# A change to a kernel

A Trainium2 kernel in Tile. Each change is traced through the code before it is run; then its result is given, and at the end why.

## The inputs

From the reference program:

~~~python
D_MODEL = 1024
BATCH = 1
SEQ = 256
DEPTH = 2
N_A = DEPTH // 2
N_B = DEPTH - N_A
CONV_WIDTH = 31
N_HEADS = 8
HEAD_DIM = 64
V_DIM = 2 * HEAD_DIM
QK_WIDTH = 2 * N_HEADS * HEAD_DIM
V_WIDTH = N_HEADS * V_DIM
N_BUCKETS = 32
MAX_DISTANCE = 128
Q_BLOCK = 128
N_EXPERTS = 16
N_GROUPS = 4
EXPERTS_PER_GROUP = N_EXPERTS // N_GROUPS
TOP_K = 2
D_EXPERT = 512
ALPHA = (2.0 * DEPTH) ** 0.25
BETA = (8.0 * DEPTH) ** -0.25
LN_EPS = 1e-5
DEPTH_2 = 1
N_META = 16
SSD_HEAD_DIM = 64
SSD_INNER = D_MODEL
SSD_HEADS = SSD_INNER // SSD_HEAD_DIM
SSD_GROUPS = 2
SSD_STATE = 128
SSD_CONV = 4
CHUNK = 128
SB_HEAD_DIM = 64
SB_WIDTH = D_MODEL
SB_HEADS = SB_WIDTH // SB_HEAD_DIM
MIX_WIDTH = SSD_INNER + SB_WIDTH
D_FF = 256 * ((8 * D_MODEL // 3 + 255) // 256)
FFN_CONV = 3
EPS = 1e-6
XBC_WIDTH = SSD_INNER + 2 * SSD_GROUPS * SSD_STATE
OFF_Z = 0
OFF_XBC = OFF_Z + SSD_INNER
OFF_DT = OFF_XBC + XBC_WIDTH
OFF_Q = OFF_DT + SSD_HEADS
OFF_K = OFF_Q + SB_WIDTH
OFF_V = OFF_K + SB_WIDTH
def setup_inputs(seed=0):
    out = dict(first_inputs(seed))
    for name, value in second_inputs(seed + 1).items():
        if name != "x":
            out[name + "_2"] = value
    return out
def setup_inputs(seed=0):
    import zlib
    import numpy as np
    out = dict(_drawn_inputs(seed))
    spreads = {}
    factors = {'b_subln_g': 2.852, 'ssd_conv_b_2': 6.832, 'ffn_conv_b_2': 8.0}
    for name, (base, spread) in spreads.items():
        noise = np.random.default_rng([zlib.crc32(name.encode()), seed]).standard_normal(out[name].shape)
        drawn = base * np.exp(spread * noise) if base else spread * noise
        out[name] = __import__('jax').numpy.asarray(drawn.astype(out[name].dtype))
    for name, factor in factors.items():
        out[name] = (out[name] * factor).astype(out[name].dtype)
    return out
~~~

## The kernel

This version passes the check below. Parts that the changes do not touch are left out, as marked.

~~~python
import math
from contextlib import ExitStack
import ml_dtypes
import numpy as np
import concourse.bass as bass
import concourse.tile as tile
from concourse import mybir
F32 = mybir.dt.float32
FR = mybir.dt.float32r
BF16 = mybir.dt.bfloat16
I32 = mybir.dt.int32
AF = mybir.ActivationFunctionType
ALU = mybir.AluOpType
AX = mybir.AxisListType
P = 128
D = 1024
KT = D // P
T = 256
TB = T // P
# ... lines 20 to 24 left out
NE = 16
# ... lines 26 to 46 left out
TAPS = 4
# ... lines 48 to 55 left out
COLS = {
    "a": [("b_pw1", 16), ("w_dw", KT * CW), ("b_dw", KT), ("a_g", KT), ("a_b", KT)],
    "m": [("subln_g", 1), ("mix_g0", KT), ("mix_b0", KT), ("ffn_g0", KT), ("ffn_b0", KT), ("mix_g1", KT), ("mix_b1", KT),
          ("router_w", KT * NE), ("groups", NE)],
# ... lines 60 to 62 left out
COL_AT = {}
# ... lines 64 to 68 left out
ROWS = [("b_pw2", D), ("mix_g0", D), ("mix_b0", D), ("ffn_g0", D), ("ffn_b0", D), ("mix_g1", D), ("mix_b1", D),
        ("ffn_post", D), ("router_b", NE), ("dt_bias", 16), ("a_log", 16), ("lam", 256)]
ROW_AT = {}
# ... lines 72 to 76 left out
def shape_constants():
# ... lines 78 to 81 left out
    return {
        "m": {"ident": np.eye(P), "iota": np.broadcast_to(1 + np.arange(CAP), (P, CAP)), "tie": np.broadcast_to(tie.reshape(1, 16), (P, 16))},
# ... lines 84 to 104 left out
CST, CST_AT = {}, {}
# ... lines 106 to 114 left out
def pack(I):
# ... lines 116 to 144 left out
    c["router_w"] = g["router_w"].reshape(KT, P, NE).transpose(1, 0, 2).reshape(P, -1)
    c["groups"] = (np.arange(P)[:, None] % 32 == np.arange(NE)[None, :]).astype(np.float32)
# ... lines 147 to 174 left out
    for l in range(DEPTH):
        us = []
        for p in range(NE // 2):
# ... lines 178 to 198 left out
class Net:
    LAG = LAGS[0]
    def __init__(self, tc, I, out, dbg=None):
        self.tc = tc
        self.nc = tc.nc
        self.I = I
# ... lines 205 to 208 left out
        self.live = []
# ... lines 210 to 214 left out
        self.held = {}
# ... lines 216 to 221 left out
        self.held[name] = pool.tile(list(src.shape), BF16 if name[-1] == "b" else F32, name=name)
        dma(self.held[name], src)
    def col(self, name, j=0, n=1):
        g, at = COL_AT[name]
        return self.held[f"cols_{g}"][:, at + j:at + j + n]
    def cst(self, name):
        g, at, n = CST_AT[name]
        return self.held[f"cst_{g}"][:, at:at + n]
    def row(self, name, pool, tag, late=False):
        at, n = ROW_AT[name]
        t = pool.tile([P, n], F32, tag=tag, name=f"row_{name}")
        src = self.I["rows"]
        (self.load if late else self.nc.scalar.dma_start)(t, bass.AP(tensor=src.tensor, offset=src.offset + at, ap=[[0, P], [1, n]]))
# ... lines 235 to 237 left out
    def bank(self, name):
        return self.ps.tile([P, 512], F32, tag="ps", name=name)
    def pool(self, ctx, name, bufs, side="right", **k):
        return ctx.enter_context(self.tc.tile_pool(name=name, bufs=bufs, side=side, reuse_waits="tile", **k))
    def order(self, phases):
        plan = []
        add = lambda nm, *ix: plan.extend((nm, i, s) for i in ix for s in range(2))
# ... lines 245 to 267 left out
        t = self.rings[ring].tile([P, 1024], F32, tag="unit", name=f"u_{nm}_{i}_{s}")
# ... lines 269 to 294 left out
    def after(self, ins, prev):
        self.tc.add_manual_dep(ins.ins, prev.ins.name, mybir.DependencyInfo(mybir.DependencyClass.NoSync, mybir.DependencyReason.DATA), reason="order")
        return ins
    def expect(self, label, prev, engines=(mybir.EngineType.PE,)):
        self.tc.mark_branch_hint_location(label, "LikelyTaken", engines)
        ends = [b.instructions[-1] for b in self.tc._region_blocks() if len(b.instructions)]
        hint, = [i for i in ends if isinstance(i, mybir.BassTileBranchHintPlaceholder)]
        self.tc.add_manual_dep(hint, prev.ins.name, mybir.DependencyInfo(mybir.DependencyClass.NoSync, mybir.DependencyReason.DATA), reason="order")
# ... lines 303 to 306 left out
    def warm(self, n):
        pw = self.bank("warm")
        for _ in range(n):
            m = self.nc.tensor.matmul(pw, self.warm_b, self.warm_b[:, 0:1].to_broadcast([P, 512]), start=True, stop=True)
            self.tc.keep_in_program_order(m)
    def split_half(self, w, s, lo=None, pin=None):
        nc = self.nc
        w = w[s]
        h = self.wsp.tile([P, 1024], FR, tag="wh", name="wh")
        l = self.wsp.tile([P, 1024], FR, tag="wl", name="wl")
# ... lines 317 to 321 left out
        if lo == "both":
            for eng, c in ((nc.vector, slice(0, 512)), (nc.gpsimd, slice(512, 1024))):
                eng.tensor_tensor(l[:, c], w[:, c], h[:, c].bitcast(F32), ALU.subtract)
        else:
            eng.tensor_tensor(l, w, h.bitcast(F32), ALU.subtract)
# ... lines 327 to 367 left out
    def normalize(self, src, dst, name, table=None):
        nc = self.nc
        mv = self.tiny.tile([P, TB, 2], F32, tag="bnmv", name=f"mv_{name}")
        for tb in range(TB):
# ... lines 372 to 382 left out
        for tb in range(TB):
            c = slice(tb, tb + 1)
            nc.vector.tensor_scalar(dst[tb][:, :512], src[tb][0], mv[:, tb, 0:1], r[:, c], op0=ALU.subtract, op1=ALU.mult)
# ... lines 386 to 388 left out
    def to_fm(self, src, evac, name):
        nc = self.nc
        for i in range(KT // 2):
            bank = self.bank(f"fm_{name}{i}").rearrange("p (j t) -> p j t", j=2)
            for tb in range(TB):
                for j in range(2):
                    nc.tensor.transpose(bank[:, j, tb * P:(tb + 1) * P], src[tb][:, (2 * i + j) * P:(2 * i + j + 1) * P], self.ident)
# ... lines 396 to 458 left out
    def inject(self, name):
        xs = [self.act.tile([P, D], F32, tag=f"xacc{tb}", name=f"inj_{name}{tb}") for tb in range(TB)]
        for tb in range(TB):
# ... lines 462 to 466 left out
    def first_loads(self, between=lambda: None):
# ... lines 468 to 476 left out
        self.ident = self.cst("ident")
        self.rbias = self.row("router_b", self.const, "router_b")
    def rel_bias(self, pool):
# ... lines 480 to 489 left out
        nc.scalar.dma_start(self.vecd, vec.unsqueeze(1).to_broadcast([NH, P, 384]))
# ... lines 491 to 498 left out
    def phase_a(self, late, early, c3):
# ... lines 500 to 503 left out
        xh = a.tile([P, KT, T], FR, tag="ah", name="xh")
        xl = a.tile([P, KT, T], FR, tag="al", name="xl")
# ... lines 506 to 511 left out
        for q in range(4):
            s = slice(2 * q, 2 * q + 2)
# ... lines 514 to 517 left out
            nc.vector.tensor_tensor(xl[:, s], xT[:, s], xh[:, s].bitcast(F32), ALU.subtract)
# ... lines 519 to 524 left out
        AT = [0] + [CONV_SHARED + i * CW for i in range(NPE - 1)]
        hph = e1.tile([P, NPE, PADW + T], FR, name="hph")
        hpl = e1.tile([P, NPE, PADW + T], FR, name="hpl")
        NW = AT[-1] + CW
        wch = e1.tile([P, NW], FR, name="wch")
        wcl = e1.tile([P, NW], F32, name="wcl")
        for at, j, n in ((0, CONV_PE[0], CONV_SHARED), (CONV_SHARED, CONV_PE[1], NW - CONV_SHARED)):
            taps = self.col("w_dw", j * CW, n)
            nc.gpsimd.tensor_copy(wch[:, at:at + n], taps)
            nc.gpsimd.tensor_tensor(wcl[:, at:at + n], taps, wch[:, at:at + n].bitcast(F32), ALU.subtract)
        def diags():
            n = 0
            for i in range(NPE):
                for k in range(0, taps_of(i), TAPS):
                    t = e4.tile([P, 2, TAPS, P], FR, tag="dg", name=f"dg{i}_{k}")
                    at, m = AT[i] + k, min(TAPS, taps_of(i) - k)
                    for s, w in enumerate((wch.bitcast(F32), wcl)):
                        if n < DIAGS or n % 2:
                            for q in range(m):
                                d = nc.scalar.activation(t[:, s, q], self.ident, AF.Copy, scale=w[:, at + q:at + q + 1])
                                if n == 0 and s == 0 and q == 0:
                                    self.tc.keep_in_program_order(d)
                        else:
                            nc.gpsimd.tensor_tensor(t[:, s, :m], self.ident.unsqueeze(1).to_broadcast([P, m, P]),
                                                    w[:, at:at + m].unsqueeze(2).to_broadcast([P, m, P]), ALU.mult)
                    n += 1
                    yield t
        def split_h(j):
            i = CONV_PE.index(j)
            nc.scalar.activation(hph[:, i], hp[:, j], AF.Copy)
            nc.gpsimd.tensor_tensor(hpl[:, i], hp[:, j], hph[:, i].bitcast(F32), ALU.subtract)
# ... lines 556 to 565 left out
        res = [self.act.tile([P, D], F32, tag=f"xacc{tb}", name=f"res{tb}") for tb in range(TB)]
        n = [self.act.tile([P, D], F32, tag=f"x{tb}", name=f"n{tb}") for tb in range(TB)]
        for j in range(KT):
# ... lines 569 to 580 left out
            sg = e2.tile([P, T], F32, tag="sg", name=f"sg{j}")
            nc.scalar.activation(sg, pb[:, 0], AF.Sigmoid, bias=self.col("b_pw1", KT + j))
            nc.vector.scalar_tensor_tensor(hp[:, j, PADW:], pb[:, 1], self.col("b_pw1", j), sg, op0=ALU.add, op1=ALU.mult)
# ... lines 584 to 587 left out
        for tb in range(TB):
            self.load(res[tb], self.I["x"][tb * P:(tb + 1) * P])
        for i, j in enumerate(CONV_PE):
            pc = self.bank(f"cv{j}")[:, :T]
            n_taps = taps_of(i)
            for c in range(0, n_taps, TAPS):
                t = dg.pop(0) if dg else next(dgs)
                for k in range(c, min(c + TAPS, n_taps)):
                    s = slice(k, k + T)
# ... lines 597 to 604 left out
        for tb in range(TB):
            halves.append([self.bank(f"ty{tb}{h}") for h in range(2)])
            for j in range(KT):
                nc.tensor.transpose(halves[tb][j // 4][:, j % 4 * P:(j % 4 + 1) * P], y[:, j, tb * P:(tb + 1) * P], self.ident)
# ... lines 609 to 613 left out
        sh = a.tile([P, KT, T], FR, tag="ah", name="sh")
        sl = a.tile([P, KT, T], FR, tag="al", name="sl")
        def evac(j, pt):
            s = a2.tile([P, T], F32, tag="sil", name=f"sil{j}")
            nc.scalar.activation(s, pt, AF.Silu, bias=self.col("a_b", j), scale=self.col("a_g", j))
            nc.vector.tensor_copy(sh[:, j], s)
            nc.vector.tensor_tensor(sl[:, j], s, sh[:, j].bitcast(F32), ALU.subtract)
        self.to_fm(n, evac, "s")
        for tb in range(TB):
# ... lines 623 to 630 left out
        self.open_ring(c3, "ring4", RING4)
        return res
    def proj_q(self, nm, units, ah, al, done, pp=None, lo=None):
        pp = pp or [[self.bank(f"{nm}_{tb}{nh}") for nh in range(2)] for tb in range(TB)]
        k0 = 0
        for u in units:
            w = self.unit(nm, u)
            hl = {}
            steps = [(kk, tb, nh) for kk in range(2) for tb in range(TB) for nh in range(2)]
            if u == KT // 2 - 1:
                steps.sort(key=lambda x: x[1:])
            for kk, tb, nh in steps:
                if kk not in hl:
                    hl[kk] = self.split_half(w, kk, lo=lo if not k0 else None)
                    k0 += 1
                wh, wl = hl[kk]
                k = 2 * u + kk
                s = slice(nh * 512, nh * 512 + 512)
                t = slice(tb * P, tb * P + P)
                self.mm3(pp[tb][nh], ah[:, k, t], al[:, k, t], wh[:, s], wl[:, s], k == 0, k == KT - 1)
                if k == KT - 1:
                    done(tb, nh, pp[tb][nh])
        return pp
    def mix_rows(self, l, late=True):
        return [self.row(f"mix_{c}{l}", self.yy, t, late) for c, t in (("g", "yh"), ("b", "yl"))]
    def moe(self, l, n, gname, bname, last_rings, rows):
        nc = self.nc
        with ExitStack() as ctx:
            b1 = self.pool(ctx, f"mb1_{l}", 1)
            b2 = self.pool(ctx, f"mb2_{l}", 2)
            self.LAG = LAGS[1]
            self.retire = {r: f"moe{l}" for r in last_rings}
            xacc = n
            xnh, xnl = [], []
            for tb in range(TB):
                xnh.append(self.act.tile([P, D], FR, tag=f"x{tb}", name=f"nh_{l}{tb}"))
                xnl.append(b1.tile([P, D], FR, tag=f"nl{tb}", name=f"nl_{l}{tb}"))
                nc.scalar.activation(xnh[tb], n[tb], AF.Copy)
            g_row, b_row = rows
            x1T = b1.tile([P, KT, T], F32, tag="xe", name=f"x1T{l}")
            def evac(j, pt):
                d = x1T[:, j]
                if j // 2 % 2 == 0:
                    nc.vector.tensor_scalar(d, pt, self.col(gname, j), self.col(bname, j), op0=ALU.mult, op1=ALU.add)
                else:
                    nc.scalar.activation(d, pt, AF.Identity, bias=self.col(bname, j), scale=self.col(gname, j))
            self.to_fm(n, evac, f"x1T{l}")
            lg = self.bank(f"lg{l}")
            for k in range(KT):
                r = slice(32 * (k % 4), 32 * (k % 4) + 32)
                nc.tensor.matmul(lg[r, :T], self.col("router_w", NE * k, 32), x1T[:, k], start=k < 4, stop=k >= 4)
            lgs = b1.tile([P, T], F32, tag="h", name=f"lgs{l}")
            nc.scalar.activation(lgs, lg[:, :T], AF.Copy)
            pa = self.bank(f"aff{l}")
            for tb in range(TB):
                nc.tensor.matmul(pa[:, tb * NE:(tb + 1) * NE], lgs[:, tb * P:(tb + 1) * P], self.col("groups", 0, NE), start=True, stop=True)
            aff = b1.tile([P, TB, NE], F32, name=f"affs{l}")
            nc.scalar.activation(aff, pa[:, :TB * NE].rearrange("p (t e) -> p t e", t=TB), AF.Sigmoid)
# ... lines 689 to 695 stand in the diff
                for tb in range(TB):
                    nc.vector.tensor_tensor(st[:, tb], self.cst("iota").unsqueeze(1).to_broadcast([P, 4, CAP]),
                                            posm[:, tb, 4 * g:4 * g + 4].unsqueeze(2).to_broadcast([P, 4, CAP]), ALU.is_equal)
                return st
            def gather(g, st):
                xe = b1.tile([P, KT, 2 * P], F32, tag="xe", name=f"xe{l}{g}")
                for i in range(KT // 2):
                    px = self.bank(f"px{l}{g}{i}").rearrange("p (k s) -> p k s", k=2)
                    for k in range(2):
                        j = 2 * i + k
                        c = slice(j * P, (j + 1) * P)
                        for tb in range(TB):
                            sel = st[:, tb].rearrange("p e s -> p (e s)")
                            i0 = nc.tensor.matmul(px[:, k], xnh[tb][:, c], sel, start=tb == 0, stop=False)
                            if g:
                                self.after(i0, self.upped)
                            nc.tensor.matmul(px[:, k], xnl[tb][:, c], sel, start=False, stop=tb == TB - 1)
                        if k:
                            nc.scalar.activation(xe[:, j], px[:, k], AF.Identity, bias=self.col(bname, j), scale=self.col(gname, j))
                        else:
# ... lines 716 to 732 stand in the diff
                self.upped = nc.tensor.matmul(ps[64:128], b, rb, start=first, stop=last)
            def two_halves(i, s, k):
                return [self.half(f"moe{l}", i + e, s).rearrange("p (k n) -> p k n", k=k) for e in range(2)]
            def up(p, q, xe, name):
                ps = self.bank(f"{name}{l}{p}")
                for h in range(2):
                    for s in range(2):
                        wa, wb = two_halves(12 * p + 4 * q + 2 * h, s, 2)
                        for kk in range(2):
                            k = 4 * h + 2 * s + kk
                            o = P * (p % 2)
                            col2(ps, xe[:, k, o:o + 64], xe[:, k, o + 64:o + 128], wa[:, kk], wb[:, kk], k == 0, k == KT - 1)
                return ps
            def combine(yh, yl, sT, p, last=None, tbs=range(TB)):
                pin = (lambda ins: self.after(ins, self.upped)) if last and p < 7 or tbs == [0] else lambda ins: None
                for tb in tbs:
                    for nh in range(2):
                        pc = last[tb][nh] if last else self.bank(f"pc{l}{p}{tb}{nh}")
                        s = slice(nh * 512, nh * 512 + 512)
                        pin(nc.tensor.matmul(pc, sT[:, tb], yh[:, s], start=not last, stop=False))
                        pin(nc.tensor.matmul(pc, sT[:, tb], yl[:, s], start=False, stop=not last or p == 7))
# ... lines 754 to 761 stand in the diff
                self.after(nc.vector.scalar_tensor_tensor(xacc[tb], n[tb], ALPHA, g_row, op0=ALU.mult, op1=ALU.mult), self.taken)
                nc.vector.scalar_tensor_tensor(xacc[tb], b_row, ALPHA, xacc[tb], op0=ALU.mult, op1=ALU.add)
            prev = sums = None
            def split(tb, high, low, eng):
                xh, xl = [self.act.tile([P, D], FR, tag=t, name=f"x{c}_{l}{tb}") for c, t in (("h", high), ("l", low))]
                nc.scalar.activation(xh, xacc[tb], AF.Copy)
                eng.tensor_tensor(xl, xacc[tb], xh.bitcast(F32), ALU.subtract)
                return xh, xl
            def residual(tb, xh, xl):
                for nh in range(2):
                    s = slice(nh * 512, (nh + 1) * 512)
                    nc.tensor.matmul(sums[tb][nh], identr, xh[:, s], start=True, stop=False)
                    nc.tensor.matmul(sums[tb][nh], identr, xl[:, s], start=False, stop=False)
# ... lines 775 to 787 stand in the diff
                if p == 7:
                    residual(1, *parts)
                h = b1.tile([P, DE], F32, tag="h", name=f"h{l}{p}")
                nc.scalar.activation(h, pg, AF.Silu)
                if p == 7:
                    self.preload("natural_log_exp_and_others")
                nc.vector.tensor_tensor(h, h, pu, ALU.mult)
                if p == 0:
# ... lines 796 to 804 stand in the diff
                pt = self.bank(f"pht{l}{p}").rearrange("p (k s) -> p k s", k=4)
                for k in range(4):
                    nc.tensor.transpose(pt[:, k], h[:, k * P:(k + 1) * P], self.ident)
# ... lines 808 to 814 stand in the diff
                for hh in range(2):
                    for kk in range(2):
                        wa, wb = two_halves(12 * p + 8 + 2 * hh, kk, 1)
                        k = 2 * hh + kk
                        for nh in range(2):
                            s = slice(nh * 512, nh * 512 + 512)
                            col2(py[nh], hT[:, k, 0:64], hT[:, k, 64:128], wa[:, 0, s], wb[:, 0, s], k == 0, k == 3)
                yh = self.yy.tile([P, D], FR, tag="yh", name=f"yh{l}{p}")
                yl = self.yy.tile([P, D], FR, tag="yl", name=f"yl{l}{p}")
                for nh in range(2):
                    s = slice(nh * 512, nh * 512 + 512)
                    nc.scalar.activation(yh[:, s], py[nh], AF.Copy, scale=gc)
                    nc.vector.scalar_tensor_tensor(yl[:, s], py[nh], gc, yh[:, s].bitcast(F32), op0=ALU.mult, op1=ALU.subtract)
                prev = (yh, yl, sT, p)
            combine(*prev, sums)
            if f"y{2 * l + 1}0" in self.dbg:
                for tb in range(TB):
                    t = self.act.tile([P, D], F32, tag=f"xacc{tb}", name=f"d_{l}{tb}")
                    for nh in range(2):
                        nc.vector.tensor_copy(t[:, nh * 512:(nh + 1) * 512], sums[tb][nh])
                    self.dump(f"y{2 * l + 1}{tb}", t)
        self.LAG = LAGS[0]
        return [self.act.tile([P, D], F32, tag=f"xacc{tb}", name=f"y_{l}{tb}") for tb in range(TB)], sums
    def rank(self, pool, v, n, name):
        nc = self.nc
        g = v.shape[1]
        vi = v.unsqueeze(2).to_broadcast([P, g, n, n])
        vj = v.unsqueeze(3).to_broadcast([P, g, n, n])
        tie = self.cst("tie").rearrange("p (j i) -> p j i", j=4)[:, :n, :n].unsqueeze(1).to_broadcast([P, g, n, n])
        d = pool.tile([P, g, n, n], F32, tag="h", name=f"rkd_{name}")
        nc.vector.tensor_tensor(d, vi, vj, ALU.subtract)
        nc.vector.tensor_tensor(d, d, tie, ALU.is_ge)
        rk = pool.tile([P, g, n], F32, tag=f"rk{g}", name=f"rk_{name}")
        nc.vector.tensor_reduce(rk, d, AX.X, ALU.add)
        return rk
    def route(self, l, b1, aff):
        nc = self.nc
        t1 = lambda name, shape, dt=F32, tag=None: b1.tile(shape, dt, tag=tag or name, name=f"{name}{l}")
        sel = t1("sel", [P, TB * NG, EG])
        nc.vector.tensor_tensor(sel.rearrange("p (t g) e -> p t (g e)", t=TB), aff, self.rbias.unsqueeze(1).to_broadcast([P, TB, NE]), ALU.add)
        rk = self.rank(b1, sel, EG, f"e{l}")
        top = t1("top", [P, TB * NG, EG])
        nc.vector.scalar_tensor_tensor(sel, rk, 1.5, sel, op0=ALU.is_lt, op1=ALU.mult)
        gs = t1("gs", [P, TB, NG])
        nc.vector.tensor_reduce(gs.rearrange("p t g -> p (t g)"), sel, AX.X, ALU.add)
        nc.vector.tensor_scalar(top, rk, 1.5, None, op0=ALU.is_lt)
        rg = self.rank(b1, gs, NG, f"g{l}")
        mask = t1("mask", [P, TB, NE], tag="sel")
        maskb = t1("maskb", [P, TB, NE], BF16)
        for m in (maskb, mask):
            nc.vector.scalar_tensor_tensor(m.rearrange("p t (g e) -> p (t g) e", g=NG), rg.rearrange("p t g -> p (t g)").unsqueeze(2).to_broadcast([P, TB * NG, EG]),
                                           0.5, top, op0=ALU.is_lt, op1=ALU.mult)
        pp = self.bank(f"pos{l}")
        nc.tensor.matmul(pp[:, 0:16], self.cst("before"), maskb[:, 0], start=True, stop=True)
        nc.tensor.matmul(pp[:, 16:32], self.cst("ones_b"), maskb[:, 0], start=True, stop=False)
        nc.tensor.matmul(pp[:, 16:32], self.cst("before"), maskb[:, 1], start=False, stop=True)
        nc.tensor.matmul(pp[:, 32:48], self.cst("ones_b"), maskb[:, 0], start=True, stop=False)
        nc.tensor.matmul(pp[:, 32:48], self.cst("ones_b"), maskb[:, 1], start=False, stop=True)
        nmf = t1("nmf", [P, 1])
        nc.vector.tensor_reduce(nmf, pp[:, 32:48], AX.X, ALU.max)
        nmax = t1("nmax", [P, 1], I32)
        nc.vector.tensor_copy(nmax, nmf)
        posm = t1("posm", [P, TB, NE])
        nc.vector.scalar_tensor_tensor(posm, pp[:, 0:32].rearrange("p (t e) -> p t e", t=TB), 1.0, mask, op0=ALU.add, op1=ALU.mult)
        self.warm(W["pos"][l])
        gates = t1("gates", [P, TB, NE])
        nc.vector.tensor_tensor(gates, aff, mask, ALU.mult)
        gsum = t1("gsum", [P, TB])
        nc.vector.tensor_reduce(gsum, gates, AX.X, ALU.add)
        nc.vector.reciprocal(gsum, gsum)
        nc.vector.tensor_tensor(gates, gates, gsum.unsqueeze(2).to_broadcast([P, TB, NE]), ALU.mult)
        return posm, nmax, gates
    def overflow(self, l, b1, xnh, xnl, identr, gname, bname, posm, gates, nmax, xacc):
        nc, tc = self.nc, self.tc
        units = self.I[f"moe{l}"]
        def chunk(p, i, kk):
            w = self.yy.tile([P, D], F32, tag="yl", name="ovw")[:, :512]
            nc.sync.dma_start(w, units[bass.ds(p * 12 + i, 1), :, kk * 512:(kk + 1) * 512].rearrange("o p n -> p (o n)"))
            return w
        count = nc.values_load(nmax[0:1, 0:1], min_val=0, max_val=T)
        with tc.If(count > CAP, label=f"over{l}"):
            gov = b1.tile([P, TB, NE], F32, tag="top", name=f"gov{l}")
            nc.vector.scalar_tensor_tensor(gov, posm, CAP + 0.5, gates, op0=ALU.is_gt, op1=ALU.mult)
            for tb in range(TB):
                xT = b1.tile([P, KT, P], F32, tag="xe", name="ovx")
                for h in range(2):
                    pt = self.bank("ovt").rearrange("p (k s) -> p k s", k=4)
                    for k in range(4):
                        j = 4 * h + k
                        c = slice(j * P, (j + 1) * P)
                        nc.tensor.matmul(pt[:, k], xnh[tb][:, c], identr, start=True, stop=False)
                        nc.tensor.matmul(pt[:, k], xnl[tb][:, c], identr, start=False, stop=True)
                        nc.vector.tensor_scalar(xT[:, j], pt[:, k], self.col(gname, j), self.col(bname, j), op0=ALU.mult, op1=ALU.add)
                with tc.For_i(0, NE // 2) as p:
                    for s in range(2):
                        pq = []
                        for q in range(2):
                            ps = self.bank(f"ov{q}")
                            for k in range(KT):
                                nc.tensor.matmul(ps, xT[:, k], chunk(p, 4 * q + 2 * (k // 4) + s, k % 4), start=k == 0, stop=k == KT - 1)
                            pq.append(ps)
                        hh = self.yy.tile([P, 2, DE], F32, tag="yh", name="ovh")
                        h, hT = hh[:, 0], hh[:, 1].rearrange("p (k s) -> p k s", k=4)
                        nc.scalar.activation(h, pq[0], AF.Silu)
                        nc.vector.tensor_tensor(h, h, pq[1], ALU.mult)
                        pt = self.bank("ovt").rearrange("p (k s) -> p k s", k=4)
                        for k in range(4):
                            nc.tensor.transpose(pt[:, k], h[:, k * P:(k + 1) * P], self.ident)
                        nc.vector.tensor_copy(hT, pt)
                        for nh in range(2):
                            ps = self.bank("ovy")
                            for k in range(4):
                                nc.tensor.matmul(ps, hT[:, k], chunk(p, 8 + 2 * (k // 2) + s, 2 * (k % 2) + nh), start=k == 0, stop=k == 3)
                            x = xacc[tb][:, nh * 512:(nh + 1) * 512]
                            nc.vector.scalar_tensor_tensor(x, ps, gov[:, tb, s:s + 1], x, op0=ALU.mult, op1=ALU.add)
                    sh = b1.tile([P, NE - 2], F32, tag="sel", name="ovsh")
                    nc.vector.tensor_copy(sh, gov[:, tb, 2:])
                    nc.vector.tensor_copy(gov[:, tb, :NE - 2], sh)
    def attention(self, n, c3):
# ... lines 934 to 938 left out
        if self.vecd is None:
# ... lines 940 to 946 left out
        xh = ex.tile([P, KT, T], FR, name="cxh")
        xl = ex.tile([P, KT, T], FR, name="cxl")
        def evac(j, pt):
            t = e4.tile([P, 384], F32, tag="e", name=f"xt{j}")[:, :T]
            self.moved = nc.scalar.activation(t, pt, AF.Identity, bias=self.col("ffn_b0", j), scale=self.col("ffn_g0", j))
            nc.vector.tensor_copy(xh[:, j], t)
            (nc.gpsimd if j in (1, 3, 5) else nc.vector).tensor_tensor(xl[:, j], t, xh[:, j].bitcast(F32), ALU.subtract)
# ... lines 954 to 962 left out
        xacc = n
        def dense(nm, u, done):
# ... lines 965 to 975 left out
            if nm == "wk":
                done(slice(0, 2), pb)
        V = [e1.tile([P, D], F32, name=f"V{tb}") for tb in range(TB)]
        def values(nh):
            pp = [self.bank(f"wv{nh}{tb}") for tb in range(TB)]
            for u in range(2):
                w = self.unit("wv", 2 * nh + u)
                for s in range(2):
                    wh, wl = [t.rearrange("p (k m) -> p k m", k=2) for t in self.split_half(w, s)]
                    for kk in range(2):
                        k = 4 * u + 2 * s + kk
                        for tb in range(TB):
                            t = slice(tb * P, tb * P + P)
# ... lines 989 to 1002 left out
        def scores(u, kt, qt):
            bt = bias(u)
            pbs = {}
            for b in range(2):
                for hh in range(2):
                    pbs[hh, b] = self.bank(f"sc{u}{hh}{b}")
                for q in range(2):
                    for hh in range(2):
                        r = slice(64 * hh, 64 * hh + 64)
# ... lines 1012 to 1019 left out
            for b in range(2):
                for hh in range(2):
# ... lines 1022 to 1026 left out
                    nc.vector.tensor_reduce(m[:, 0:1], e[:, :256], AX.X, ALU.max, negate=True)
                    nc.vector.tensor_reduce(m[:, 1:2], e[:, 256:], AX.X, ALU.max, negate=True)
# ... lines 1029 to 1031 left out
            for hh in range(2):
# ... lines 1033 to 1035 left out
                for i, s in enumerate((slice(0, 256), slice(256, 384))):
# ... lines 1037 to 1041 left out
        def flipped(u, ps):
            pTs = []
            for hh in range(2):
                pt = self.bank(f"pT{u}{hh}")
                for i in range(3):
                    nc.tensor.transpose(pt[:, i * P:(i + 1) * P], ps[hh][:, i * P:(i + 1) * P], self.ident)
                pT = e2.tile([P, 384], F32, tag="pT", name=f"pTs{u}{hh}")
                nc.scalar.activation(pT, pt[:, :384], AF.Copy)
                pTs.append(pT)
            return pTs
        def attend(u, pTs):
            po = self.bank(f"av{u}").rearrange("p (q h d) -> p q h d", q=2, h=2)
            for hh in range(2):
                pT = pTs[hh]
                vs = slice((2 * u + hh) * P, (2 * u + hh + 1) * P)
# ... lines 1057 to 1066 left out
            nc.vector.tensor_tensor(o.rearrange("p q h d -> p (q h) d"), po.rearrange("p q h d -> p (q h) d"),
                                    r.unsqueeze(2).to_broadcast([P, 4, P]), ALU.mult)
            return o
        def finish(u, o):
            pt = self.bank(f"oT{u}").rearrange("p (h t) -> p h t", h=2)
            for hh in range(2):
                for q in range(2):
                    nc.tensor.transpose(pt[:, hh, q * P:(q + 1) * P], o[:, q, hh], self.ident)
            s = slice(2 * u, 2 * u + 2)
            nc.scalar.activation(oh[:, s], pt, AF.Copy, scale=gl)
            nc.vector.scalar_tensor_tensor(ol[:, s], pt, gl, oh[:, s].bitcast(F32), op0=ALU.mult, op1=ALU.subtract)
        kq = project(0)
        self.tc.keep_in_program_order(nc.vector.tensor_tensor(lpp, lp[:, :, 0], lp[:, :, 1], ALU.mult))
        nc.vector.tensor_reduce(le, lpp, AX.X, ALU.add)
        nc.scalar.activation(le, le, AF.Exp)
        nc.vector.tensor_tensor(nlam, le[:, 1:2], le[:, 0:1], ALU.subtract)
# ... lines 1083 to 1086 left out
        for tb in range(TB):
            self.tc.keep_in_program_order(nc.vector.scalar_tensor_tensor(xacc[tb], n[tb], ALPHA, g_row, op0=ALU.mult, op1=ALU.mult))
            nc.vector.scalar_tensor_tensor(xacc[tb], b_row, ALPHA, xacc[tb], op0=ALU.mult, op1=ALU.add)
        oh = a.tile([P, NH, T], FR, tag="coh", name="coh")
        ol = a.tile([P, NH, T], FR, tag="col", name="col")
# ... lines 1092 to 1108 left out
        add = lambda tb, nh, pp: nc.vector.tensor_tensor(
            xacc[tb][:, nh * 512:(nh + 1) * 512], pp, xacc[tb][:, nh * 512:(nh + 1) * 512], ALU.add)
# ... lines 1111 to 1122 left out
        self.norm_rows(xacc, "l1", AF.Sigmoid)
        late.close()
        self.open_ring(c3, "ring4", RING4)
        return xacc
    def second(self, n):
        tc, nc = self.tc, self.nc
        self.flush()
        with ExitStack() as ctx:
# ... lines 1131 to 1139 left out
            xih = e1.tile([P, KT, L], FR, tag="xih", name="xih")
            xil = e1.tile([P, KT, L], FR, tag="xil", name="xil")
# ... lines 1142 to 1145 left out
    def tile_p(self, wh, wl, pb, rh, rl, at, n):
        wh, wl = [t.rearrange("p (k m) -> p k m", k=KT) for t in (wh, wl)]
        for k in range(KT):
            self.mm3(pb, wh[:, k], wl[:, k], rh[:, k, at:at + n], rl[:, k, at:at + n], k == 0, k == KT - 1)
    def mixer(self, ctx, n, hT, xih, xil, e1):
# ... lines 1151 to 1170 left out
        def evac(j, pt):
            self.moved = nc.scalar.activation(hT[:, j, NMETA:], pt, AF.Identity, bias=self.col("fin_b", j), scale=self.col("fin_g", j))
            nc.vector.tensor_scalar(xih[:, j], hT[:, j], self.col("mix_pre", j), None, op0=ALU.mult)
            nc.vector.scalar_tensor_tensor(xil[:, j], hT[:, j], self.col("mix_pre", j), xih[:, j].bitcast(F32), op0=ALU.mult, op1=ALU.subtract)
# ... lines 1175 to 1192 left out
        wdh = s1.tile([P, KT, 16], FR, name="wdh")
        wdl = s1.tile([P, KT, 16], FR, name="wdl")
        wd = self.col("w_dt", 0, KT * 16).rearrange("p (k n) -> p k n", k=KT)
        nc.vector.tensor_copy(wdh, wd)
        nc.vector.tensor_tensor(wdl, wd, wdh.bitcast(F32), ALU.subtract)
        def dense(done, at=0, n=L, nm="win", rhs=None):
# ... lines 1199 to 1208 left out
            self.tile_p(wh, wl, pb, rh, rl, at, n)
# ... lines 1210 to 1231 left out
        def vtrans(j):
            pv = self.bank(f"vt{j}")
            for b, at in enumerate(ROWS_AT):
                nc.tensor.transpose(pv[:, b * P:(b + 1) * P], vfs[j][:, at:at + P], self.ident)
            nc.scalar.activation(VT[:, :, j * P:(j + 1) * P], pv[:, :3 * P].rearrange("p (b d) -> p b d", b=3), AF.Copy)
        st = {}
# ... lines 1238 to 1241 left out
        def rms_h():
# ... lines 1243 to 1248 left out
            for c, at in enumerate(ROWS_AT):
                mm(pm[:, L + c:L + c + 1], sqa[:, at:at + P], self.cst("mean")[:, 0:1], start=True, stop=True)
# ... lines 1251 to 1255 left out
        def ssd_dt():
# ... lines 1257 to 1264 left out
            for c, at in enumerate(ROWS_AT):
                nc.tensor.transpose(pd[:, c * SH:(c + 1) * SH], df[:, at:at + P], self.ident[:SH, :SH])
            x, u, s, q = f3("dtx"), f3("dtu"), f3("dts"), f3("dtq")
            v = nc.vector
            v.tensor_tensor(x, pd[:, :3 * SH].rearrange("p (c h) -> p c h", c=3), st["rt"].unsqueeze(2).to_broadcast([P, 3, SH]), ALU.mult)
            v.tensor_tensor(x, x, db.unsqueeze(1).to_broadcast([P, 3, SH]), ALU.add)
# ... lines 1271 to 1274 left out
        def ssd_dt2():
# ... lines 1276 to 1287 left out
            v.tensor_tensor(dt, dt, self.cst("last").unsqueeze(2).to_broadcast([P, 3, SH]), ALU.mult)
            v.scalar_tensor_tensor(Adt, dt, -1.0, al.unsqueeze(1).to_broadcast([P, 3, SH]), op0=ALU.mult, op1=ALU.mult)
# ... lines 1290 to 1313 left out
        def btrans():
            pb = self.bank("pBT").rearrange("p (c g n) -> p c g n", c=2, g=2)
            for c in range(2):
                for g in range(2):
                    nc.tensor.transpose(pb[:, c, g], BC[:, g, c * P:(c + 1) * P], self.ident)
            nc.scalar.activation(BT, pb, AF.Copy)
        def cbmat():
            for g in range(2):
                pc = self.bank(f"pcb{g}")[:, :NM]
                for at, (q, w) in zip(ROWS_AT, QC):
                    mm(pc[:, q:q + w], BC[:, g, at:at + P], BC[:, 2 + g, q + M0:q + M0 + w], start=True, stop=True)
# ... lines 1325 to 1328 left out
        def xtrans(j):
            px = self.bank(f"pxs{j}")
            for c, at in enumerate(ROWS_AT):
                nc.tensor.transpose(px[:, c * P:(c + 1) * P], xs[:, j, at:at + P], self.ident)
            s = slice(j * P, (j + 1) * P)
            hs = slice(2 * j, 2 * j + 2)
            nc.vector.tensor_tensor(Xdt[:, :, s].rearrange("p c (h d) -> p c h d", h=2), px[:, :3 * P].rearrange("p (c h d) -> p c h d", c=3, h=2),
                                    dt[:, :, hs].unsqueeze(3).to_broadcast([P, 3, 2, 64]), ALU.mult)
        def xdecay(j):
            s = slice(j * P, (j + 1) * P)
            hs = slice(2 * j, 2 * j + 2)
            for c in range(2):
                nc.gpsimd.tensor_tensor(Xdd[c][:, s].rearrange("p (h d) -> p h d", h=2), Xdt[:, c, s].rearrange("p (h d) -> p h d", h=2),
                                        dec[:, c, hs].unsqueeze(2).to_broadcast([P, 2, 64]), ALU.mult)
        prev = [self.act.tile([P, D], F32, tag=f"xacc{c}", name=f"prev{c}") for c in range(2)]
        def states(g):
            s = slice(512 * g, 512 * g + 512)
# ... lines 1346 to 1348 left out
            nc.scalar.activation(prev[0][:, s], ps[0], AF.Copy)
            v3 = lambda t: t.rearrange("p (h d) -> p h d", h=8)
            nc.vector.tensor_tensor(v3(prev[1][:, s]), v3(ps[0]), cdec[:, 8 * g:8 * g + 8].unsqueeze(2).to_broadcast([P, 8, 64]), ALU.mult)
            nc.vector.tensor_tensor(prev[1][:, s], ps[1], prev[1][:, s], ALU.add)
        tiles = [(8, BC[:, 0]), (9, BC[:, 1]), (10, BC[:, 2]), (11, BC[:, 3])] + [(t, xs[:, t]) for t in range(KT)]
# ... lines 1354 to 1370 left out
        for t in range(21):
            if t == 20:
                dense(qkdone(0, 0), at=M0, n=NM)
            elif t < 3:
# ... lines 1375 to 1377 left out
                elif t == 2:
# ... lines 1379 to 1389 left out
        oh = s1.tile([P, KT, NM], FR, name="soh")
        ol = s1.tile([P, KT, NM], FR, name="sol")
# ... lines 1392 to 1398 left out
        def ssd_head(h):
# ... lines 1400 to 1405 left out
            if i == 0:
                yd[j] = self.bank(f"yd{j}")
                for c, (q, w) in enumerate(QC[1:]):
                    mm(yd[j][:, q + YO:q + YO + w], prev[c][:, j * P:(j + 1) * P], BC[:, 2 + g, q + M0:q + M0 + w], start=True, stop=True)
                eA = s2.tile([P, W2], F32, tag="eA", name=f"eA{j}")
                for e in range(2):
                    r = slice(64 * e, 64 * e + 64)
# ... lines 1413 to 1426 left out
        nones = s1.tile([P, P], FR, name="nones_r")
        nc.vector.tensor_copy(nones, self.cst("nones"))
        ntri = s1.tile([P, P], FR, name="ntri_r")
        nc.vector.tensor_copy(ntri, self.cst("ntri"))
        zs, ws = {}, {}
        parts = e1.tile([P, KT, NM], FR, tag="mixT", name="zparts").rearrange("p k n -> p (k n)")[:, :4 * NZ].rearrange("p (h s n) -> p h s n", h=2, s=2)
        def sb_scores(j):
            qT, kT = qk[j, 0], qk[j, 1]
            add = dict(start=False, stop=True, skip_group_check=True)
            rows = [slice(64 * i, 64 * i + 64) for i in range(2)]
            z2 = [self.bank(f"z{2 * j + i}") for i in range(2)]
            for at, (q, w), n in zip(ROWS_AT, ((0, N1), (N1, N2), (N1 + N2, N3)), (0, P - M0, 2 * P - M0)):
                for z, r in zip(z2, rows):
                    mm(z[:, q:q + w], kT[r, at:at + P], qT[r, n:NM], **(add if q else dict(start=True, stop=True)))
            out = []
            for i, z in enumerate(z2):
# ... lines 1443 to 1454 left out
                nc.vector.tensor_tensor(el, e, eh.bitcast(F32), ALU.subtract)
                out.append((eh, el))
            return out
        def sb_sum(h, e):
# ... lines 1459 to 1464 left out
            for x in e:
                mm(z[:, N1 - N2:N1 + N2].rearrange("p (r n) -> p r n", r=2)[:, :, N2 - N3:], nones, x[:, N1 + N2:].unsqueeze(1).to_broadcast([P, 2, N3]), **add)
            w = ws[h] = s2.tile([P, NZ], F32, tag="zw", name=f"zw{h}")
            nc.scalar.activation(w, z[:, :NZ], AF.Exp)
        def sb_out(j):
            po = self.bank(f"sbo{j}")[:, :NM]
            for c, (q, at, n) in enumerate(((0, 0, N1), (P - M0, N1, N2), (2 * P - M0, N1 + N2, N3))):
                for i in range(2):
                    h = 2 * j + i
                    mm(po[64 * i:64 * i + 64, q:NM], VT[:, c, h * 64:h * 64 + 64], ws[h][:, at:at + n], start=c == 0, stop=c == 2)
            nc.scalar.activation(oh[:, j], po, AF.Copy, scale=self.col("sb_g", j))
            nc.vector.scalar_tensor_tensor(ol[:, j], po, self.col("sb_g", j), oh[:, j].bitcast(F32), op0=ALU.mult, op1=ALU.subtract)
# ... lines 1477 to 1482 left out
        def zdone(j):
            def done(pb):
                if pb is not None:
# ... lines 1486 to 1493 left out
        for j in range(KT):
# ... lines 1495 to 1498 left out
            for i in range(2):
                if j < KT - 1:
                    dense(qkdone(j + 1, i), **({} if i else dict(at=M0, n=NM)))
                else:
                    dense(zraw(i), at=M0, n=NM)
                if i:
                    ssd_out(j, Ms)
                elif j:
# ... lines 1507 to 1514 left out
        dense(late.append, at=M0, n=NM)
# ... lines 1516 to 1518 left out
        for j in range(KT):
            if j < 3:
                zdone(j)(late[0] if j == 2 else None)
            else:
                dense(zdone(j), at=M0, n=NM)
# ... lines 1524 to 1528 left out
        for j in range(KT):
# ... lines 1530 to 1533 left out
            nc.vector.scalar_tensor_tensor(yl[:, j], y[:, j], self.col("ssd_g", j), yh[:, j].bitcast(F32), op0=ALU.mult, op1=ALU.subtract)
# ... lines 1535 to 1556 left out
    def ffn(self, hT, mixT, e1):
        nc = self.nc
        with ExitStack() as ctx:
# ... lines 1560 to 1562 left out
            xh = e1.tile([P, KT, L], FR, tag="xih", name="fxh")[:, :, :NM]
            xl = e1.tile([P, KT, L], FR, tag="xil", name="fxl")[:, :, :NM]
# ... lines 1565 to 1585 left out
            def back(tb, h):
                pt = self.bank(f"hm{tb}{h}")
# ... lines 1588 to 1677 left out
    I = {}
    for name, v in arrays.items():
        I[name] = nc.dram_tensor(f"in_{name}", v.shape, mybir.dt.from_np(v.dtype), kind="ExternalInput").ap()
# ... lines 1681 to 1685 left out
~~~

## The check

Each version is built for the chip and then run in the instruction-level simulator with its race detector on. The run must end, and the outputs must be finite and agree with the reference within bounds. A version can fail by a data race, a semaphore race, a deadlock, NaN or inf, wrong values, a read of memory that it has not written, or a refusal by the build. The simulator fills memory that was never written with NaN and refuses most reads of bytes that still belong to an earlier tile. Tile gives a tile its slot at its first write; tiles of one tag take their slots in the order in which the code first writes them, while other ready work may be reordered; a deadlock over slots is found when the kernel is built.

## Change 1, to the kernel above

~~~diff
--- before.py
+++ after.py
@@ -689,7 +689,13 @@
             self.warm(W["lg"])
             for tb in range(TB):
                 self.tc.keep_in_program_order(nc.vector.tensor_tensor(xnl[tb], n[tb], xnh[tb].bitcast(F32), ALU.subtract))
+            idg = b1.tile([P, TB, P + 2 * NE], FR, name=f"idg{l}")
+            identr = idg[:, 0, :P]
+            nc.gpsimd.tensor_copy(idg[:, :, :P], self.ident.unsqueeze(1).to_broadcast([P, TB, P]))
             posm, nmax, gates = self.route(l, b1, aff)
+            gate_hl = idg[:, :, P:].rearrange("p t (e s) -> p t e s", s=2)
+            nc.vector.tensor_copy(gate_hl[:, :, :, 0], gates)
+            nc.vector.tensor_tensor(gate_hl[:, :, :, 1], gates, gate_hl[:, :, :, 0].bitcast(F32), ALU.subtract)
             sTs = b1.tile([P, 2, TB, P], FR, tag="sT", name=f"sT{l}")
             def select(g):
                 st = b1.tile([P, TB, 4, CAP], FR, tag="S", name=f"S{l}{g}")
@@ -716,17 +722,17 @@
                             self.taken = nc.vector.tensor_scalar(xe[:, j], px[:, k], self.col(gname, j), self.col(bname, j), op0=ALU.mult, op1=ALU.add)
                 return xe
             def slots(p, st):
-                pt = self.bank(f"pst{l}{p}")
+                pt = self.bank(f"pst{l}{p}")[:, :TB * (P + 2 * NE)].rearrange("p (t s) -> p t s", t=TB)
                 sT = sTs[:, p % 2]
                 q = 2 * (p % 2)
                 gc = b2.tile([P, 1], F32, tag="gc", name=f"gc{l}{p}")
                 for tb in range(TB):
-                    nc.tensor.transpose(pt[:, tb * P:(tb + 1) * P], st[:, tb, q:q + 2].rearrange("p e s -> p (e s)").bitcast(F32), self.ident)
+                    nc.tensor.matmul(pt[:, tb], st[:, tb, q:q + 2].rearrange("p e s -> p (e s)"), idg[:, tb], start=True, stop=True)
+                nc.vector.tensor_copy(sT, pt[:, :, :P])
                 for e in range(2):
-                    for tb in range(TB):
-                        nc.tensor.matmul(pt[64 * e:64 * e + 64, TB * P:TB * P + 1], st[:, tb, q + e].bitcast(F32), gates[:, tb, 2 * p + e:2 * p + e + 1], start=tb == 0, stop=tb == TB - 1)
-                nc.vector.tensor_copy(sT, pt[:, :TB * P].rearrange("p (t s) -> p t s", t=TB))
-                nc.vector.tensor_copy(gc, pt[:, TB * P:TB * P + 1])
+                    r = slice(64 * e, 64 * e + 64)
+                    at = P + 4 * p + 2 * e
+                    nc.vector.tensor_reduce(gc[r], pt[r, :, at:at + 2], AX.XY, ALU.add)
                 return sT, gc
             def col2(ps, a, b, ra, rb, first, last):
                 nc.tensor.matmul(ps[0:64], a, ra, start=first, stop=last)
@@ -754,8 +760,6 @@
                         if not last:
                             nc.vector.tensor_tensor(xacc[tb][:, s], pc, xacc[tb][:, s], ALU.add)
             st = select(0)
-            identr = b1.tile([P, P], FR, name=f"identr{l}")
-            nc.vector.tensor_copy(identr, self.ident)
             self.preload(AF.Silu)
             xe = gather(0, st)
             for tb in range(TB):
@@ -775,13 +779,15 @@
             for p in range(8):
                 if p == 7:
                     parts = split(0, "x0", "x1", nc.gpsimd)
+                if p == 1:
+                    self.expect(f"over{l}", self.upped)
                 pg = up(p, 0, xe, "pg")
                 if p == 7:
                     sums = [[self.bank(f"sum{l}{tb}{nh}") for nh in range(2)] for tb in range(TB)]
                     residual(0, *parts)
                     parts = split(1, "xacc0", "x0", nc.vector)
                 if p == 1:
-                    self.expect(f"over{l}", self.upped)
+                    self.overflow(l, b1, xnh, xnl, identr, gname, bname, posm, gates, nmax, xacc)
                 if p > 1:
                     sg[p] = slots(p, st)
                 pu = up(p, 1, xe, "pu")
@@ -796,9 +802,6 @@
                     sg = {q: slots(q, st) for q in range(2)}
                 elif p % 2 and p < 7:
                     st = select(p // 2 + 1)
-                    if p == 1:
-                        combine(*prev)
-                        self.overflow(l, b1, xnh, xnl, identr, gname, bname, posm, gates, nmax, xacc)
                     xe = gather(p // 2 + 1, st)
                 else:
                     combine(*prev, sums, [0])
@@ -808,7 +811,7 @@
                 hT = b1.tile([P, 4, P], F32, tag="h", name=f"hT{l}{p}")
                 nc.scalar.activation(hT[:, 0:2], pt[:, 0:2], AF.Copy)
                 nc.vector.tensor_copy(hT[:, 2:4], pt[:, 2:4])
-                if p > 1:
+                if p:
                     combine(*prev, sums, range(TB) if p % 2 and p < 7 else [1])
                 sT, gc = sg.pop(p)
                 py = [self.bank(f"py{l}{p}{nh}") for nh in range(2)]
~~~

### Trace

1. The diff, hunk by hunk.
- Hunk 1: new `idg` [128, 2, 160] FR in `b1`; `identr` becomes `idg[:, 0, :P]`; GpSimd writes the identity columns, VectorE writes gate high and low parts in columns 128..159.
- Hunk 2: `slots` uses one matmul per `tb` into `pt` [128, 2, 160] of a "ps" bank; `gc` comes from two `tensor_reduce`.
- Hunk 3: the old `identr` tile and its copy go.
- Hunk 4: `expect` moves before `pg`; `overflow` moves to just after `pg = up(p, 0, ...)` at p = 1. Tags "xe", "yh", "yl", "h", "ps", "top", "sel".
- Hunk 5: `combine(*prev)` and `overflow` leave the p = 1 branch.
- Hunk 6: `if p > 1` becomes `if p`, so p = 1 combines there.

2. Writers of `idg`. Columns 0..127 of both `tb`: `nc.gpsimd.tensor_copy(idg[:, :, :P], ...)`, SBUF to SBUF; GpSimd already writes FR in `nc.gpsimd.tensor_copy(wch[...], taps)` and touches no PSUM here. Columns 128 + 2e + s: s = 0 by the copy of `gates`, s = 1 by the subtract. All 160 columns of both halves are written before the first `slots`, at p = 0. `identr` is read in `overflow` and `residual`, both after the GpSimd copy. Growth is 1280 bytes less 512; no total can be formed.

3. Shapes in `slots`. `gather` has `px[:, k]` 256 wide against `sel` of 4·CAP, so CAP = 64. The stationary operand `st[:, tb, q:q + 2]` is [128 tokens, 128 slots] FR, the moving one `idg[:, tb]` is [128, 160] FR. Output `pt[:, tb]` covers columns 0..159 and 160..319 of 512, one bank, on all 128 partitions. Does the second `start=True` spoil the first result? The Trainium skill, PSUM — Partial Sum Buffer, states that a first matmul clears the written-bits of the bank and leaves the data. Neither matmul accumulates, so both results stay.

4. Orientation of `sT`. A matmul gives `lhsT.T @ rhs`: pt[slot, tb, c] = sum over tokens of st[token, slot]·idg[token, tb, c]. For c < 128 this is st transposed, as the old transpose gave; values 0 and 1. `tensor_copy(sT, pt[:, :, :P])` matches [128, 2, 128].

5. Gate columns. Expert E = 2p + e sits at 128 + 2E = P + 4p + 2e, equal to `at`. p = 0, e = 0: 128..129; p = 3, e = 1: 142..143; p = 7, e = 1: 158..159, the last in range. Partitions 64e..64e+63 are the slots of expert 2p + e, since `st[:, tb, q + e]` holds expert 4g + 2(p % 2) + e. `AX.XY` sums two `tb` and high plus low, which is the gate. Both halves of `gc` are written, input and output on the same partitions.

6. `combine` for p = 0's result. It now runs at p = 1 as `combine(*prev, sums, range(TB))` with `sums` None, so `last` is None and `tbs` is both blocks: the same call as the removed `combine(*prev)`. `sT` for q = 0 is `sTs[:, 0]`, overwritten only by `slots(2)` at p = 2, later in the code. `pin` stays off: `last` is None and `range(2) == [0]` is false. That call is sound.

7. The new place of `overflow` against tag "xe". `overflow` holds `xT = b1.tile([P, KT, P], F32, tag="xe", name="ovx")`. `b1 = self.pool(ctx, f"mb1_{l}", 1)` has one slot per tag. Tiles of tag "xe" in order: `x1T`, `xe{l}0` from `gather(0, st)`, then `ovx` (tb = 0, 1), then `xe{l}1`. Before the change the order at p = 1 was `pg`, `pu`, then `overflow`, then `gather(1)`: every reader of `xe{l}0` came before `ovx`. Now the order is `pg = up(1, 0, xe)`, `overflow`, `pu = up(p, 1, xe, "pu")`. `up` reads `xe[:, k, o:o + 64]` with o = 128, and `xe` is still `xe{l}0`.

8. Is that a cycle? `ovx` needs the single "xe" slot at its first write, the `tensor_scalar(xT[:, j], ...)` inside `tc.If(count > CAP)`. The slot comes free only after the last reader of `xe{l}0`, the matmuls of `pu` at p = 1. An `If` block is scheduled as one unit, so the block as a whole must come after `pu`(1). If nothing ties `pu`(1) after the block, the scheduler can move it ahead, as other ready work may be reordered. Whether instructions written after an `If` may be hoisted over it, the Trainium skill does not say. The other tags are therefore tested.

9. Tag "ps". The block allocates banks `ovt`, `ov0`, `ov1`, `ovy` through `self.bank`, tag "ps". `pu`(1) also takes `self.bank(f"{name}{l}{p}")`, tag "ps", and the code now writes it after those banks. Tiles of one tag are first written in code order, so `pu01` is first written after `ovt`. Its matmuls are the last readers of `xe{l}0`. For tb = 0 the first `ovt` matmuls need no "xe" slot, but `ov0` is written by `matmul(ps, xT[:, k], ...)`, which reads `ovx`. The chain is: `ovx` waits for the release of `xe{l}0`; that waits for the matmuls of `pu`(1); their bank is first written after `ov0`; `ov0` waits for `ovx`. The cycle closes on the printed lines, whichever way `count > CAP` falls at run time, because slots are assigned at build.

10. Tags "yh" and "yl". `chunk` takes `self.yy.tile(..., tag="yl")` and `hh` takes tag "yh". The removed `combine(*prev)` stood directly before `overflow` and was the last reader of `yh{l}0` and `yl{l}0`. It now comes after the block, so those tiles are live across it, and its banks `pc` follow the block's banks in tag "ps". With one slot in `yy` this is a second cycle of the same kind; the `bufs` of `yy` is in lines left out, so it is not counted.

11. The rest. `pg`(1) is live across the block, one bank of the pool; the block holds `ov0` and `ov1` together, and takes `ovt` and `ovy` banks besides; the bank count of `self.ps` is left out. Tag "h" at the block: `hT{l}0` was last read by the `py` matmuls of p = 0, so the slot is free. `xacc` is scaled before the loop, and the additions of `overflow` and `combine` commute. `expect` now pins to `self.upped` from the last `col2` of p = 0, an earlier instruction, which adds no cycle.

12. Weighing. The `idg` and `slots` rewrite closes in steps 2 to 5. The move of `overflow` puts a one-slot "xe" tile between two readers of the previous "xe" tile, and the order of tag "ps" keeps the second reader behind it. This holds on every schedule and is met at build, ahead of any simulated read; "yh"/"yl" is a possible second cycle. The forecast is a deadlock over slots found when the kernel is built.

Verdict before the run: it deadlocks (chance of passing: 5 in 100).

### Result

The version deadlocked.

~~~text
DeadlockException: Deadlock detected!
Tile u_moe0_36_0_2551 (needed by I-2552, InstDMACopy from kernel.py::269) is waiting for a slot of tag 'unit' of pool 'ring4' (bufs=4); all of that tag's slots are held by u_moe0_16_1_1745, u_moe0_17_1_1747, u_moe0_18_0_1749, u_moe0_19_0_1751.
Tile S02_2898 (needed by I-2899, InstTensorTensor from kernel.py::703) is waiting for a slot of tag 'S' of pool 'mb1_0' (bufs=1); all of that tag's slots are held by S01_2570.
Tile ovx_2102 (needed by I-2099, BassTileConditionalBlock from kernel.py::898) is waiting for a slot of tag 'xe' of pool 'mb1_0' (bufs=1); all of that tag's slots are held by xe00_1875.
Tile u_moe0_34_1_2543 (needed by I-2544, InstDMACopy from kernel.py::269) is waiting for a slot of tag 'unit' of pool 'ring1' (bufs=6); all of that tag's slots are held by u_moe0_16_0_1738, u_moe0_17_0_1740, u_moe0_18_1_1929, u_moe0_19_1_1931, u_moe0_20_0_1937, u_moe0_21_0_1939.
Tile u_moe0_40_0_2660 (needed by I-2661, InstDMACopy from kernel.py::269) is waiting for a slot of tag 'unit' of pool 'ring2' (bufs=16); all of that tag's slots are held by u_moe0_20_1_1945, u_moe0_21_1_1947, u_moe0_22_0_1954, u_moe0_22_1_1962, u_moe0_23_0_1956, u_moe0_23_1_1964, u_moe0_24_0_1970, u_moe0_24_1_1978, u_moe0_25_0_1972, u_moe0_25_1_1980, u_moe0_32_0_2069, u_moe0_32_1_2077, u_moe0_33_0_2071, u_moe0_33_1_2079, u_moe0_34_0_2535, u_moe0_35_0_2537.
Tile u_moe0_44_1_2707 (needed by I-2708, InstDMACopy from kernel.py::269) is waiting for a slot of tag 'unit' of pool 'ring3' (bufs=4); all of that tag's slots are held by u_moe0_26_0_2013, u_moe0_26_1_2021, u_moe0_27_0_2015, u_moe0_27_1_2023.
Tile u_moe0_46_1_2731 (needed by I-2732, InstDMACopy from kernel.py::269) is waiting for a slot of tag 'unit' of pool 'ring5' (bufs=8); all of that tag's slots are held by u_moe0_28_0_2029, u_moe0_28_1_2037, u_moe0_29_0_2031, u_moe0_29_1_2039, u_moe0_30_0_2053, u_moe0_30_1_2061, u_moe0_31_0_2055, u_moe0_31_1_2063.
[cut]
~~~

## Trying a fix

Steps 7 to 9 found it: `ovx_2102` of block I-2099 waits for tag 'xe' (bufs=1), held by `xe00_1875`, still needed by `pu`(1). The block must follow `pu`(1) and precede `gather(1)`. Step 10's likely one-slot `yh`/`yl` cycle needs the p = 0 `combine` before it.

~~~diff
--- before.py
+++ after.py
@@ -787,9 +787,10 @@
                     residual(0, *parts)
                     parts = split(1, "xacc0", "x0", nc.vector)
-                if p == 1:
-                    self.overflow(l, b1, xnh, xnl, identr, gname, bname, posm, gates, nmax, xacc)
                 if p > 1:
                     sg[p] = slots(p, st)
                 pu = up(p, 1, xe, "pu")
+                if p == 1:
+                    combine(*prev)
+                    self.overflow(l, b1, xnh, xnl, identr, gname, bname, posm, gates, nmax, xacc)
                 if p == 7:
                     residual(1, *parts)
@@ -812,5 +813,5 @@
                 nc.scalar.activation(hT[:, 0:2], pt[:, 0:2], AF.Copy)
                 nc.vector.tensor_copy(hT[:, 2:4], pt[:, 2:4])
-                if p:
+                if p > 1:
                     combine(*prev, sums, range(TB) if p % 2 and p < 7 else [1])
                 sT, gc = sg.pop(p)
~~~

Every reader of `xe00` and of the p = 0 `yh` and `yl` now stands before the block, and `xe01` is written after it, so these slot waits point backwards. Each expert pair is still combined once. The new risk is banks: `pg`(1) and `pu`(1) may be live across the block, with the bank count left out, but `Silu` and the product need nothing from it. The untested gate columns and the earlier hint remain. A pass is likely. Chance of passing: 82 in 100.

The patched version passed the check.

The pass confirms the two moves together: `overflow` after `pu` and the p = 0 `combine` ahead of it. The second rests on a guess at the left-out `bufs` of `yy`, which no run tested alone. The sentence that the block must follow `pu`(1) and precede `gather(1)` is too strict: tag "xe" only asks that no reader of its current tile comes after the block, and for that tag alone the place between `pu`(3) and `gather(2)` would serve as well. The patch cures the fault and keeps `idg`, the new `slots` and the early `expect`; it gives up the block's place between `pg` and `pu` and the later `combine`. The patched version was not run on a chip.

## Why change 1 failed

The deciding rule: a `b1` tag has one slot, and Tile gives it to a new tile only after the last reader of the old one. In the original kernel `overflow` stood after `pu`, with `combine(*prev)` directly before it, so no reader was left. What kept `pu` behind the block is likely the bank order of step 9; the printed part of the message does not show it.

On a chip. The build stops while the instructions are being ordered, so no program exists and nothing reaches a chip.

The trace in hindsight. The forecast was right. Step 7 decided it, and the message confirms its wait. A detail is false: steps 1 and 11 count tag "h" among the block's tags, but `overflow` allocates no tile of it (its `h` is a view of `hh`, tag "yh"); this did not affect the forecast. On step 8's doubt: `S01`, written after the block, already holds its slot, so later work can move ahead of an `If`; `pu` did not. Step 8 says that the block as a whole must wait, and the message has the block itself waiting for the slot; the chain that step 9 draws inside the block, through `ov0`, is not needed for that wait. Step 9's link through tag "ps" is likely; the printed message does not name it. Step 10 rested on the left-out `bufs` of `yy`; the printed part shows no such wait, and the patched version lacks that hazard, since `combine(*prev)` precedes the block. Step 11 rested on the left-out bank count; in the patched version the code writes `pg` and `pu` before the block and reads them after it, and the build found no deadlock. Steps 2 to 5 stand: the patched version keeps the `idg` and `slots` rewrite as it was and passes.

To carry over. When a call that allocates tiles, a `tc.If` block included, moves earlier in a Tile kernel, list every tag it takes from a `bufs=1` pool and check that the last reader of that tag's current tile still comes before it in the code. A reader left after the call closes a cycle when something, such as the order of another shared tag, also keeps it behind the call. For a tag with more slots, and a call without a control-flow block (`tc.If`, `tc.For_i` or the like), count the tiles that are still to be read against the slots in the same way.
